# A change to a kernel

A Trainium2 kernel in raw Bass. Each change is traced through the code before it is run; then its result is given, and at the end why.

## The inputs

From the reference program:

~~~python
D_MODEL = 1024
BATCH = 1
SEQ = 256
DEPTH = 2
GRID_W = 64
CTX_LEN = 256
N_MOD = 9
RET_HEADS = 4
RET_DK = 256
RET_DV = 512
RET_CHUNK = 128
ATT_HEADS = 8
ATT_KV_HEADS = 2
ATT_HD = 128
Q_BLOCK = 128
FFN_DIM = 2816
ROPE_THETA = 10000.0
EPS = 1e-6
N_RET = (DEPTH + 1) // 2
N_ATT = DEPTH // 2
ADA_SCALE = 0.5
kernel_name = "hybrid_retention_gqa_macaron_dit"
F32 = jnp.float32
_drawn_inputs = setup_inputs
def setup_inputs(seed: int = 0) -> dict:
    key = jax.random.key(seed)
    ks = jax.random.split(key, 20)
    D = D_MODEL
    nrm = lambda k, shp, fan: jax.random.normal(k, shp, F32) * fan ** -0.5
    ret_in = RET_HEADS * (2 * RET_DK + 2 * RET_DV)
    att_in = (ATT_HEADS + 2 * ATT_KV_HEADS) * ATT_HD
    base = jnp.log(-jnp.log1p(-(2.0 ** (-5.0 - jnp.arange(RET_HEADS, dtype=F32)))))
    return {
        "x": jax.random.normal(ks[0], (BATCH, SEQ, D), F32),
        "c": jax.random.normal(ks[1], (BATCH, D), F32),
        "ctx": jax.random.normal(ks[2], (BATCH, CTX_LEN, D), F32),
        "c_ctx": jax.random.normal(ks[3], (D,), F32),
        "ada_w": nrm(ks[4], (DEPTH, D, N_MOD * D), D) * ADA_SCALE,
        "ada_b": 0.01 * jax.random.normal(ks[5], (DEPTH, N_MOD * D), F32),
        "norm_g": 1.0 + 0.02 * jax.random.normal(ks[6], (DEPTH, 3, D), F32),
        "ffn_w1": nrm(ks[7], (DEPTH, 2, D, 2 * FFN_DIM), D),
        "ffn_w2": nrm(ks[8], (DEPTH, 2, FFN_DIM, D), FFN_DIM),
        "ret_w_in": nrm(ks[9], (N_RET, D, ret_in), D),
        "ret_w_out": nrm(ks[10], (N_RET, RET_HEADS * RET_DV, D), RET_HEADS * RET_DV),
        "ret_decay_f": base[None] + 0.01 * jax.random.normal(ks[11], (N_RET, RET_HEADS), F32),
        "ret_decay_b": base[None] + 0.01 * jax.random.normal(ks[12], (N_RET, RET_HEADS), F32),
        "att_w_qkv": nrm(ks[13], (N_ATT, D, att_in), D),
        "att_w_o": nrm(ks[14], (N_ATT, ATT_HEADS * ATT_HD, D), ATT_HEADS * ATT_HD),
        "att_q_gain": 1.0 + 0.02 * jax.random.normal(ks[15], (N_ATT, ATT_HD), F32),
        "att_k_gain": 1.0 + 0.02 * jax.random.normal(ks[16], (N_ATT, ATT_HD), F32),
        "final_g": 1.0 + 0.02 * jax.random.normal(ks[17], (D,), F32),
    }
def setup_inputs(seed=0):
    import zlib
    import numpy as np
    out = dict(_drawn_inputs(seed))
    spreads = {}
    factors = {'ada_b': 4.237, 'norm_g': 5.705, 'att_q_gain': 8.0, 'att_k_gain': 8.0, 'final_g': 2.869}
    for name, (base, spread) in spreads.items():
        noise = np.random.default_rng([zlib.crc32(name.encode()), seed]).standard_normal(out[name].shape)
        drawn = base * np.exp(spread * noise) if base else spread * noise
        out[name] = __import__('jax').numpy.asarray(drawn.astype(out[name].dtype))
    for name, factor in factors.items():
        out[name] = (out[name] * factor).astype(out[name].dtype)
    return out
~~~

## The kernel

This version passes the check below. Parts that the changes do not touch are left out, as marked.

~~~python
from contextlib import ExitStack
import concourse.bass as bass
from concourse import mybir
F32 = mybir.dt.float32
F32R = mybir.dt.float32r
ALU = mybir.AluOpType
ACT = mybir.ActivationFunctionType
AX_X = mybir.AxisListType.X
P = 128
D = 1024
KD = D // P
LAT = 256
CTX = 256
N = LAT + CTX
# ... lines 15 to 18 left out
RH, RDK, RDV = 4, 256, 512
AH, AKV, AHD = 8, 2, 128
# ... lines 21 to 26 left out
UNITS_FFN = sum(HALVES) + 2 * KD
UNITS_RET_HEAD = 8
U_FFN = {(0, 0): 0}
U_RET = UNITS_FFN
U_FFN[(0, 1)] = U_RET + RH * UNITS_RET_HEAD
U_FFN[(1, 0)] = U_FFN[(0, 1)] + UNITS_FFN
U_GQA = U_FFN[(1, 0)] + UNITS_FFN
# ... lines 34 to 73 left out
class Steps:
# ... lines 75 to 82 left out
    def mark(self, ins):
        ins.then_inc(self.sem, 1)
        self.local += 1
        return self.it * self.per + (self.base + self.local)
def build(nc, x, ctx, vecs, dec, consts, ada_w, units, out):
    stack = ExitStack()
    with stack:
        def sb(name, shape, dt=F32):
            return stack.enter_context(nc.sbuf_tensor(name, shape, dt))
        def sem(name):
            return stack.enter_context(nc.semaphore(name))
# ... lines 94 to 96 left out
        a_hi = sb("a_hi", [P, 15, N], F32R)
        a_lo = sb("a_lo", [P, 15, N], F32R)
# ... lines 99 to 103 left out
        park = sb("park", [P, 8, N])
        tmp = sb("tmp", [P, 2, N])
# ... lines 106 to 118 left out
        lg = sb("lg", [P, 2 * RH])
        dec_row = sb("dec_row", [1, 2 * RH])
        smx, snb, sden, sinv = (band[:, 0, 2 * AH * i:2 * AH * (i + 1)] for i in range(4))
        mark = sb("mark", [P, 1])
        job_diag = [diag, acc[:, :, :].rearrange("p c n -> p (c n)")]
        pair = stack.enter_context(nc.psum_tensor("pair", [P, 2, 2, N], F32))
        ps_s = stack.enter_context(nc.psum_tensor("ps_s", [P, N], F32))
        psx = stack.enter_context(nc.psum_tensor("psx", [P, 3, N], F32))
        ident = cst[:, C_ID:C_ID + P]
        ones = cst[:, C_ONE:C_ONE + P]
        diff = cst[:, C_D:C_D + BAND]
        rcos, rsin = cst[:, C_RC:C_RC + LAT], cst[:, C_RS:C_RS + LAT]
        acos, asin = cst[:, C_AC:C_AC + LAT], cst[:, C_AS:C_AS + LAT]
        vrows = tmp[:, 0, 0:2 * P]
        o_buf, sg_buf = park[:, 0:4, :], park[:, 4:8, :]
        names = """consts_in vecs_in dec_in x_in raw_landed0 raw_landed1 ada_landed0 ada_landed1 acc_half x_sq o_sum pro_acc pro_landed0 pro_landed1 pro_landed2 pro_landed3 pro_landed4 pro_landed5 pro_landed6 pro_landed7
# ... lines 135 to 141 stand in the diff
        ada_landed = [S["ada_landed0"], S["ada_landed1"]]
        pro_landed = [S[f"pro_landed{a}"] for a in range(ADA_PRO)]
        def f32(ap):
            return ap.bitcast(F32)
        pro_slot = [xT[:, 0:4, :].rearrange("p c n -> p (c n)"), raw[:, 0, :], ada[:, :],
                    park[:, 0:4, :].rearrange("p c n -> p (c n)"), xT[:, 4:8, :].rearrange("p c n -> p (c n)"),
                    raw[:, 1, :], raw[:, 1, :], park[:, 4:8, :].rearrange("p c n -> p (c n)")]
        pro_acc = [acc[:, :, :]] + [t.rearrange("p (c n) -> p c n", c=2) for t in (sq[:, :], tmp[:, 0, :], tmp[:, 1, :])]
        block = stack.enter_context(nc.Block())
        @block.sync
        def _(sp):
# ... lines 153 to 157 left out
            def load_ada_half(a, half):
                cols = slice(half * UNIT // 2, (half + 1) * UNIT // 2)
                sp.dma_start(ada[:, cols].unsqueeze(1), ada_w[bass.ds(a, 1), :, cols].rearrange("u p n -> p u n")
                             ).then_inc(ada_landed[half], 16)
            def load_ada(a):
                if isinstance(a, int) and a == ADA_PRO:
# ... lines 164 to 168 left out
                if not (isinstance(a, int) and a == DEPTH * ADA_L - 1):
# ... lines 170 to 179 left out
            xin = park[:, :, :].rearrange("p (t a) n -> p t (a n)", t=4)
# ... lines 181 to 219 left out
        def _(pe):
            mm = nc.tensor.matmul
            def mm3(dst, whi, wlo, xhi, xlo, start, stop):
                mm(dst, wlo, xhi, start=start, stop=False)
                mm(dst, whi, xlo, start=False, stop=False)
                return mm(dst, whi, xhi, start=False, stop=stop)
            def wait_unit(u):
                if not isinstance(u, int) or u > 0:
                    pe.wait_ge(S["pair_free"], u + 1)
# ... lines 229 to 243 left out
            def unit_cols(u, j, width, h0, halfway=None):
                wait_unit(u)
                whi = w_hi[:, j, :].rearrange("p (k c n) -> p k c n", k=KD, c=2)
                wlo = w_lo[:, j, :].rearrange("p (k c n) -> p k c n", k=KD, c=2)
                dst = [pair[:, j, 0, 0:width], pair[:, j, 1, 0:width]]
# ... lines 249 to 256 left out
            def unit_gu(u, j, width, h0):
                wait_unit(u)
                whi = w_hi[:, j, :].rearrange("p (c k n) -> p c k n", c=2, k=KD)
                wlo = w_lo[:, j, :].rearrange("p (c k n) -> p c k n", c=2, k=KD)
# ... lines 261 to 266 left out
            def unit_down(u, j, rows, width, u_gu):
                wait_unit(u)
                for r in range(rows):
                    pe.wait_ge(S["pair_free"], u_gu + r + 3)
# ... lines 271 to 273 left out
            def norm(n, u_prev, tiles, bank=1):
                pe.wait_ge(S["ss_ready"], NSS[n])
# ... lines 276 to 297 left out
            nc.tensor.transpose(psx[:, 0, 0:P], vrows[:, 0:P], ident).then_inc(S["pe_unit"], 1)
# ... lines 299 to 301 left out
            mm(psx[:, 1, 0:2 * RH], ones[0:1, :], dec_row[:, :], start=True, stop=True).then_inc(S["dec_mm"], 1)
# ... lines 303 to 336 left out
            pe.wait_ge(S["ss_ready"], NSS[0])
            rows_sum(ssum, 0, 4, psx[:, 2])
            pro_rows(3).then_inc(S["pro_mm"], 1)
            rows_bcast(psx[:, 1], 0, N)
# ... lines 341 to 343 left out
            def retention(hd):
                U = U_RET + 8 * hd
                h0 = H0[(0, 1)]
                for j in (0, 1):
                    unit_cols(U + j, j, N, h0)
                for j in (2, 3):
                    wait_unit(U + j)
                    whi = w_hi[:, j % 2, :].rearrange("p (k n) -> p k n", k=KD)
                    wlo = w_lo[:, j % 2, :].rearrange("p (k n) -> p k n", k=KD)
                    for t in range(4):
                        dst = pair[:, j % 2, t // 2, (t % 2) * 256:(t % 2 + 1) * 256]
                        for k in range(KD):
                            last = mm3(dst, h_hi[:, k, t * P:(t + 1) * P], h_lo[:, k, t * P:(t + 1) * P],
                                       whi[:, k], wlo[:, k], k == 0, k == KD - 1)
                    last.then_inc(S["pe_unit"], 1)
                pe.wait_ge(S["pair_free"], U + 3 + 1)
                for g in range(3):
                    for kt, q0, qn in ([(2 + g, 0, N)] if g < 2 else [(0, 0, LAT), (1, LAT, LAT)]):
                        for c in range(2):
                            last = mm3(psx[:, g, q0:q0 + qn], a_hi[:, CH_K + c, kt * P:(kt + 1) * P],
                                       a_lo[:, CH_K + c, kt * P:(kt + 1) * P], a_hi[:, CH_Q + c, 0:qn],
                                       a_lo[:, CH_Q + c, 0:qn], c == 0, c == 1)
                    last.then_inc(S["s_mm"], 1)
                unit_cols(U + 4, 0, N, h0)
                pe.wait_ge(S["s_split"], 3 * hd + 3)
                pe.wait_ge(S["pair_free"], U + 5 + 1)
                for e in range(4):
                    bank = psx[:, e % 3]
                    if e == 3:
                        pe.wait_ge(S["o_copied"], 4 * hd + 1)
                    for n, (kt, ch, c0, qn) in enumerate(((2, 0, 0, N), (3, 1, 0, N), (0, 2, 0, LAT), (1, 2, LAT, LAT))):
                        last = mm3(bank[:, 0:qn], a_hi[:, CH_V + kt, e * P:(e + 1) * P],
                                   a_lo[:, CH_V + kt, e * P:(e + 1) * P], a_hi[:, CH_S + ch, c0:c0 + qn],
                                   a_lo[:, CH_S + ch, c0:c0 + qn], n == 0, n == 3)
                    last.then_inc(S["o_mm"], 1)
                wait_unit(U + 5)
                whi = w_hi[:, 1, :].rearrange("p (k c n) -> p k c n", k=KD, c=2)
                wlo = w_lo[:, 1, :].rearrange("p (k c n) -> p k c n", k=KD, c=2)
                for c in range(2):
# ... lines 383 to 389 stand in the diff
                        pe.wait_ge(S["o_sum"], 3 * hd + 3)
                        rows_sum(ssum, S_RET + hd, 4)
                last.then_inc(S["pe_unit"], 1)
                for j in (6, 7):
# ... lines 394 to 408 stand in the diff
            norm(S_NORM[(0, 2)], 0, 4)
            ffn(0, 1, N)
            pe.wait_ge(S["mod_ready"], MODS_NORM[(1, 0)])
            norm(S_NORM[(1, 0)], 0, 4)
            ffn(1, 0, N)
# ... lines 414 to 416 left out
            U = U_GQA
            def job_sum(job):
                pe.wait_ge(S["g_sq"], job + 1)
                pe.wait_ge(S["st_sqrt"], S_GQA + job)
                rows_sum(sq if job % 2 else ssum, S_GQA + job, 4)
            def job_bcast(job):
                if job >= 2:
                    pe.wait_ge(S["kn_norm"], job - 1)
                rows_bcast(psx[:, job % 2], S_GQA + job, N, job_diag[job % 2])
            unit_cols(U, 0, N, h0)
            wait_unit(U + 1)
            whi = w_hi[:, 1, :].rearrange("p (k n) -> p k n", k=KD)
            wlo = w_lo[:, 1, :].rearrange("p (k n) -> p k n", k=KD)
            for t in range(4):
                for k in range(KD):
                    last = mm3(pair[:, 1, t // 2, (t % 2) * 256:(t % 2 + 1) * 256], h_hi[:, k, t * P:(t + 1) * P],
                               h_lo[:, k, t * P:(t + 1) * P], whi[:, k], wlo[:, k], k == 0, k == KD - 1)
# ... lines 434 to 438 left out
            for i in range(4):
                unit_cols(U + 2 + i, i % 2, LAT, h0, None if i == 0 else lambda: job_sum(1 + i))
# ... lines 441 to 443 left out
            def scores(hh):
                g = hh // (AH // AKV)
                pe.wait_ge(S["kn_lo"], 3 + hh // 2)
                if hh >= 2:
                    pe.wait_ge(S["p_exp"], 2 * (hh - 2) + 2)
                else:
                    pe.wait_ge(S["pair_free"], U + 7 + 1)
                for qb in range(2):
                    c0 = (hh % 2) * LAT + qb * P
                    last = mm3(pair[:, hh % 2, qb], a_hi[:, CH_GQ + hh // 2, c0:c0 + P],
                               a_lo[:, CH_GQ + hh // 2, c0:c0 + P], a_hi[:, g], a_lo[:, g], True, True)
                    last.then_inc(S["sc_mm"], 1)
# ... lines 456 to 461 stand in the diff
                        last = nc.tensor.transpose(psx[:, kt // 2, (kt % 2) * LAT + qb * P:(kt % 2) * LAT + (qb + 1) * P],
                                                   park[:, 2 * (hh % 2) + qb, kt * P:(kt + 1) * P], ident)
                last.then_inc(S["pt_mm"], 1)
            scores(0)
            job_bcast(5)
            scores(1)
            transposes(0)
            for hh in range(AH):
                g = hh // (AH // AKV)
                if hh + 2 < AH:
# ... lines 472 to 474 left out
                for kt in range(4):
                    pe.wait_ge(S["pt_lo"], 2 * hh + kt // 2 + 1)
                    vt = (kt % 2) * 256 + g * P
                    last = mm3(psx[:, 2, 0:LAT], a_hi[:, CH_GV + kt // 2, vt:vt + P], a_lo[:, CH_GV + kt // 2, vt:vt + P],
                               a_hi[:, CH_GP + kt // 2, (kt % 2) * LAT:(kt % 2 + 1) * LAT],
                               a_lo[:, CH_GP + kt // 2, (kt % 2) * LAT:(kt % 2 + 1) * LAT], kt == 0, kt == 3)
                last.then_inc(S["oT_mm"], 1)
                if hh + 1 < AH:
                    transposes(hh + 1)
            for i in range(4):
                j = i % 2
                wait_unit(U + 6 + i)
                whi = w_hi[:, j, :].rearrange("p (k c n) -> p k c n", k=KD, c=2)
                wlo = w_lo[:, j, :].rearrange("p (k c n) -> p k c n", k=KD, c=2)
                for k in range(KD):
                    pe.wait_ge(S["oT_lo"], k + 1)
                    src = (CH_GO + k // 2, (k % 2) * LAT)
                    for c in range(2):
                        last = mm3(pair[:, j, c, 0:LAT], whi[:, k, c], wlo[:, k, c],
                                   a_hi[:, src[0], src[1]:src[1] + LAT], a_lo[:, src[0], src[1]:src[1] + LAT],
# ... lines 495 to 499 left out
            for d in range(KD):
                pe.wait_ge(S["fin_ready"], d + 1)
                for t in range(2):
                    last = nc.tensor.transpose(pair[:, t, d // 4, (d % 4) * P:(d % 4 + 1) * P],
                                               tmp[:, d % 2, t * P:(t + 1) * P], ident)
                last.then_inc(S["fin_tr"], 1)
        @block.scalar
        def _(act):
            fn = nc.scalar.activation
            def split_hi(base, it, off, mul=2, size=UNIT):
                slot = off % 2
                act.wait_ge(raw_landed[slot], it * (8 * mul) + 16 * ((base + off) // 2 + 1))
                v = it * mul + (base + off)
                if not isinstance(v, int) or v >= 2:
                    act.wait_ge(S["pe_unit"], v)
                fn(w_hi[:, slot, 0:size], raw[:, slot, 0:size], ACT.Copy).then_inc(S["hi_ready"], 1)
# ... lines 516 to 522 stand in the diff
                if split is not None:
                    split_hi(split - 1, 0, 1)
                act.wait_ge(S["st_sum"], n + 1)
                fn(sd[:, 0:width // P], bank[:, 8:8 + width // P], ACT.Sqrt, scale=1.0 / D, bias=EPS
                   ).then_inc(S["st_sqrt"], 1)
                if l is None:
# ... lines 529 to 531 left out
                def affine(d):
# ... lines 533 to 535 left out
                    for cond in range(width // 256):
                        cols = slice(cond * 256, (cond + 1) * 256)
                        last = fn(full[:, d % 2, cols], tmp[:, d % 2, cols], ACT.Identity,
                                  scale=aff[:, d, cond:cond + 1], bias=modT[:, q0 + d, cond:cond + 1])
                    last.then_inc(S["n_full"], 1)
                for d in range(KD):
                    affine(d)
                    act.wait_ge(S["n_full"], h0 + d + 1)
                    fn(h_hi[:, d, 0:width], full[:, d % 2, 0:width], ACT.Copy).then_inc(S["n_hi"], 1)
            def ffn(l, f, width):
# ... lines 546 to 548 left out
                for half, rows in enumerate(HALVES):
                    with act.Fori(0, rows // 2) as it:
                        for j in range(2):
# ... lines 552 to 554 left out
                            fn(tmp[:, j, 0:width], pair[:, j, 0, 0:width], ACT.Silu).then_inc(S["silu_ready"], 1)
                            act.wait_ge(S["u_ready"], gg + 1)
                            fn(a_hi[:, bass.ds(2 * it + j, 1), 0:width], full[:, j:j + 1, 0:width], ACT.Copy
# ... lines 558 to 562 left out
                    def dbody(it, last_body=False):
                        for j in range(2):
                            if half and not (isinstance(it, int) and 2 * it + j == 0):
# ... lines 566 to 582 left out
            fn(lg[:, :], psx[:, 1, 0:2 * RH], ACT.Exp).then_inc(S["dec_exp"], 1)
            for d in range(KD):
# ... lines 585 to 587 left out
                fn(xT[:, d, :], pair[:, (d % 4) // 2, d % 2], ACT.Copy).then_inc(S["x_up"], 1)
                if d:
                    act.wait_ge(S["x_up"], d)
                    square_x(d - 1, (d - 1) % 2, 0, N, None)
            act.wait_ge(S["x_up"], KD)
            square_x(KD - 1, 1, 0, N, None)
            split_hi(0, 0, 0)
            nc.scalar.preload_act_table(ACT.Sqrt)
            norm(0, 0, 0, N, 1, psx[:, 2])
            ffn(0, 0, N)
            norm(1, 0, 1, N, U_RET + 1)
            def retention(hd):
                U = U_RET + 8 * hd
                for j in range(8):
                    if j < 2:
                        ch, sc = (CH_Q, 1.0) if j == 0 else (CH_K, RDK ** -0.5)
                        act.wait_ge(S["pe_unit"], U + (j + 1) + 1)
                        fn(a_hi[:, ch:ch + 2, LAT:N], pair[:, j % 2, :, LAT:N], ACT.Copy, scale=sc
                           ).then_inc(S["q_ctx_hi"], 1)
                        act.wait_ge(S["rot_ready"], 2 * hd + (j + 1))
                        fn(a_hi[:, ch:ch + 2, 0:LAT], full[:, j, :].rearrange("p (c n) -> p c n", c=2), ACT.Copy, scale=sc
                           ).then_inc(S["q_lat_hi"], 1)
                    elif j < 4:
                        if j == 2:
                            act.wait_ge(S["e_pre"], 4 * hd + 4)
                            fn(o_buf[:, :, 0:BAND], o_buf[:, :, 0:BAND], ACT.Exp).then_inc(S["e_exp"], 1)
                        act.wait_ge(S["pe_unit"], U + (j + 1) + 1)
                        fn(a_hi[:, CH_V:CH_V + 4, (j - 2) * 256:(j - 1) * 256],
                           pair[:, j % 2, :, :].rearrange("p b (t n) -> p (b t) n", t=2), ACT.Copy
                           ).then_inc(S["v_hi"], 1)
                        if j == 3:
                            for g in range(3):
                                act.wait_ge(S["ms_ready"], 3 * hd + (g + 1))
                                fn(a_hi[:, CH_S + g, :], tmp[:, g % 2, :], ACT.Copy).then_inc(S["ms_hi"], 1)
                    elif j < 6:
                        if j == 5:
                            for e in range(4):
                                act.wait_ge(S["o_copied"], 4 * hd + (e + 1))
                                if e == 0:
                                    fn(ssum[:, :], o_buf[:, 0, :], ACT.Square).then_inc(S["o_sq"], 1)
                                    continue
                                if e == 3:
                                    act.wait_ge(S["o_sum"], 3 * hd + 1)
                                fn(full[:, e % 2, :], o_buf[:, e, :], ACT.Square).then_inc(S["o_sq"], 1)
# ... lines 632 to 649 stand in the diff
            ffn(1, 0, N)
            norm(S_NORM[(1, 1)], 1, 1, N, U_GQA + 1)
            U = U_GQA
            def job_square(job):
                if job >= 2:
                    act.wait_ge(S["st_sum"], S_GQA + job - 1)
                fn((sq if job % 2 else ssum)[:, :], park[:, job, :], ACT.Square).then_inc(S["g_sq"], 1)
            def root(job):
                act.wait_ge(S["st_sum"], S_GQA + job + 1)
                act.wait_ge(S["st_diag"], S_GQA + job)
                fn(sd[:, :], ps_s[:, 8:12], ACT.Sqrt, scale=1.0 / AHD, bias=EPS).then_inc(S["st_sqrt"], 1)
            def job_swap(job):
                w = (1 if job < 2 else 2) * LAT
                act.wait_ge(S["kn_norm"], job + 1)
                fn(tmp[0:P // 2, 0, 0:w], full[P // 2:P, job % 2, 0:w], ACT.Copy)
                fn(tmp[P // 2:P, 0, 0:w], full[0:P // 2, job % 2, 0:w], ACT.Copy).then_inc(S["kn_swap"], 1)
            def job_hi(job):
                act.wait_ge(S["kn_ready"], job + 1)
                fn(a_hi[:, job if job < 2 else CH_GQ + job - 2, :], full[:, job % 2, :], ACT.Copy
                   ).then_inc(S["kn_hi"], 1)
            act.wait_ge(S["pe_unit"], U + 2)
            fn(park[:, 0:2, :], pair[:, 0, :, :], ACT.Copy).then_inc(S["pair_free"], 1)
            act.wait_ge(S["pair_free"], U + 3)
            job_square(0)
            job_square(1)
            split_hi(U, 0, 2)
# ... lines 676 to 680 left out
            act.wait_ge(S["pe_unit"], U + 3)
            fn(a_hi[:, CH_GV:CH_GV + 2, :], pair[:, 1, :, :], ACT.Copy).then_inc(S["gv_hi"], 1)
            split_hi(U, 0, 3)
            act.wait_ge(S["pair_free"], U + 4)
            for i in range(4):
                job = 2 + i
                act.wait_ge(S["pe_unit"], U + 3 + i + 1)
                fn(park[:, job, :].rearrange("p (c n) -> p c n", c=2), pair[:, i % 2, :, 0:LAT], ACT.Copy
                   ).then_inc(S["pair_free"], 1)
                act.wait_ge(S["pair_free"], U + 5 + i)
                job_square(job)
                if i:
                    job_swap(job - 1)
                split_hi(U, 0, 4 + i)
                root(job)
# ... lines 696 to 715 stand in the diff
                if hh + 2 < AH:
                    probs(hh + 2, 0)
                    probs(hh + 2, 1)
            nc.scalar.preload_act_table(ACT.Sqrt)
            for i in range(4):
                if i < 3:
                    split_hi(U, 0, 8 + i)
                for d in (2 * i, 2 * i + 1):
                    square_x(d, d % 2, SS_GQA, LAT, U + 9 + i)
# ... lines 725 to 728 left out
        def _(dve):
            V = nc.vector
            step = Steps(S["dve_step"])
            def after(value):
                dve.wait_ge(S["dve_step"], value)
# ... lines 734 to 737 left out
            def ada_sum(a, half):
# ... lines 739 to 743 left out
                for k in range(half * KD // 2, (half + 1) * KD // 2):
                    for cond in range(2):
                        s = sT[:, k, cond:cond + 1]
                        if k == 0:
                            ins = V.tensor_scalar(acc[:, cond, :], w[:, k], s, None, ALU.mult)
                        else:
                            if k % (KD // 2):
                                after(ready[cond])
                            ins = V.scalar_tensor_tensor(out=acc[:, cond, :], in0=w[:, k], scalar=s,
                                                         in1=acc[:, cond, :], op0=ALU.mult, op1=ALU.add)
                        if (k + 1) % (KD // 2) == 0 and cond == 1:
                            ins.then_inc(S[("acc_half", "acc_ready")[half]], 1)
                        else:
                            ready[cond] = step.mark(ins)
            def ada_end(a):
                ada_out(a)
                if not (isinstance(a, int) and a == DEPTH * ADA_L - 1):
# ... lines 761 to 763 left out
                V.tensor_tensor(modT[:, bass.ds(2 * a, 2), :], ps_s[:, 0:4].rearrange("p (c o) -> p c o", o=2),
                                vecT[:, bass.ds(2 * a, 2)].unsqueeze(2).to_broadcast([P, 2, 2]), ALU.add
                                ).then_inc(S["mod_ready"], 1)
            ADA_STEPS = 2 * KD - 2
            def zero_sums():
# ... lines 769 to 775 stand in the diff
            def norm_rstd(n, width, dst=diag):
                tiles = width // P
                dve.wait_ge(S["st_sqrt"], n + 1)
                r = step.mark(V.reciprocal(rs[:, 0:tiles], sd[:, 0:tiles]))
                after(r)
                for t in range(tiles):
                    last = V.tensor_scalar(dst[:, t * P:(t + 1) * P], ident, rs[:, t:t + 1], None, ALU.mult)
                last.then_inc(S["st_diag"], 1)
            def norm(n, l, third, width, split=None):
# ... lines 785 to 788 left out
                V.scalar_tensor_tensor(out=aff[:, :, :], in0=modT[:, q0 + KD:q0 + 2 * KD, :], scalar=1.0,
                                       in1=vecT[:, g0:g0 + KD].unsqueeze(2).to_broadcast([P, KD, 2]),
                                       op0=ALU.add, op1=ALU.mult)
# ... lines 792 to 797 left out
                def t(d):
                    V.tensor_tensor(tmp[:, d % 2, 0:width], xT[:, d, 0:width], psx[:, 1, 0:width], ALU.mult
# ... lines 800 to 810 left out
            def gates(l, m, factor):
                q = (l * NMOD + m) * KD
                after(step.mark(V.tensor_scalar(gate[:, :, :], modT[:, q:q + KD, :], factor, None, ALU.mult)))
            def add_x(d, src, width, done):
                dd = bass.ds(d, 1)
                for cond in range(width // 256):
                    cols = slice(cond * 256, (cond + 1) * 256)
                    ins = V.scalar_tensor_tensor(out=xT[:, dd, cols], in0=src[:, cols].unsqueeze(1),
                                                 scalar=gate[:, dd, cond], in1=xT[:, dd, cols],
                                                 op0=ALU.mult, op1=ALU.add)
                if done:
                    ins.then_inc(S["pair_free"], 1)
            def ffn(l, f, width):
                u = U_FFN[(l, f)]
                g = G_FFN[(l, f)]
                for half, rows in enumerate(HALVES):
                    def body(it, a0):
                        for j in range(2):
# ... lines 829 to 838 left out
                            V.tensor_tensor(a_lo[:, cc, 0:width], full[:, j:j + 1, 0:width],
                                            f32(a_hi[:, cc, 0:width]), ALU.subtract).then_inc(S["pair_free"], 1)
# ... lines 841 to 887 left out
            V.tensor_copy(vecT[:, :], psx[:, 0, 0:ROWS]).then_inc(S["vec_up"], 1)
            zero_sums()
            def pro_sum(i):
# ... lines 891 to 894 left out
                for k in range(KD):
                    for cond in range(2):
# ... lines 897 to 899 left out
                        else:
                            after(ready[cond])
                            ins = V.scalar_tensor_tensor(out=pro_acc[i][:, cond, :], in0=w[:, k], scalar=s,
# ... lines 903 to 911 left out
            V.tensor_scalar(lg[:, :], lg[:, :], -1.0, None, ALU.mult).then_inc(S["pair_free"], 2)
# ... lines 913 to 929 left out
            def add_o_square(hd, e):
                dve.wait_ge(S["o_sq"], 4 * hd + (e + 1))
# ... lines 932 to 934 left out
            def retention(hd):
                U = U_RET + 8 * hd
                for j in range(8):
                    p = j % 2
                    if j < 2:
# ... lines 940 to 951 left out
                        for cols, src, name in ((slice(LAT, N), pair[:, p, :, LAT:N], "q_ctx_hi"),
# ... lines 953 to 955 left out
                            ins = V.scalar_tensor_tensor(out=a_lo[:, ch:ch + 2, cols], in0=src, scalar=sc,
                                                         in1=f32(a_hi[:, ch:ch + 2, cols]), op0=ALU.mult,
                                                         op1=ALU.subtract)
                        ins.then_inc(S["pair_free"], 1)
                    elif j < 4:
                        if j == 2:
                            lf, lb = lg[:, bass.ds(hd, 1)], lg[:, bass.ds(hd + RH, 1)]
                            V.tensor_scalar(o_buf[:, 0, 0:BAND], diff, 0.0, lf, ALU.max, ALU.mult).then_inc(S["e_pre"], 1)
                            V.tensor_scalar(tmp[:, 0, 0:BAND], diff, -1.0, 0.0, ALU.mult, ALU.max)
                            v = step.mark(V.tensor_scalar(tmp[:, 1, 0:BAND], diff, -1.0, float(LAT), ALU.mult, ALU.add))
                            V.tensor_scalar(o_buf[:, 2, 0:BAND], diff, float(LAT), lf, ALU.add, ALU.mult).then_inc(S["e_pre"], 1)
                            after(v)
                            V.tensor_scalar(o_buf[:, 1, 0:BAND], tmp[:, 0, 0:BAND], lb, None, ALU.mult).then_inc(S["e_pre"], 1)
                            V.tensor_scalar(o_buf[:, 3, 0:BAND], tmp[:, 1, 0:BAND], lb, None, ALU.mult).then_inc(S["e_pre"], 1)
                            dve.wait_ge(S["e_exp"], hd + 1)
                            dve.wait_ge(S["e_pre"], 4 * hd + 4)
                            V.scalar_tensor_tensor(out=tmp[:, 0, 0:BAND], in0=diff, scalar=0.0, in1=o_buf[:, 0, 0:BAND],
                                                   op0=ALU.is_ge, op1=ALU.mult)
                            v = step.mark(V.scalar_tensor_tensor(out=tmp[:, 1, 0:BAND], in0=diff, scalar=0.0,
                                                                 in1=o_buf[:, 1, 0:BAND], op0=ALU.is_le, op1=ALU.mult))
                            V.tensor_tensor(band[:, 1, :], o_buf[:, 2, 0:BAND], o_buf[:, 3, 0:BAND], ALU.add)
                            after(v)
                            step.mark(V.tensor_tensor(band[:, 0, :], tmp[:, 0, 0:BAND], tmp[:, 1, 0:BAND], ALU.add))
                        dve.wait_ge(S["v_hi"], 2 * hd + (j - 1))
                        cols = slice((j - 2) * 256, (j - 1) * 256)
                        V.tensor_tensor(a_lo[:, CH_V:CH_V + 4, cols],
                                        pair[:, p, :, :].rearrange("p b (t n) -> p (b t) n", t=2),
                                        f32(a_hi[:, CH_V:CH_V + 4, cols]), ALU.subtract).then_inc(S["pair_free"], 1)
                        if j == 3:
                            after(band_step(step))
                            near, far = band[:, 0], band[:, 1]
                            lo_, hi_ = slice(P, BAND), slice(0, LAT)
                            def masked(g):
# ... lines 989 to 991 left out
                                V.tensor_tensor(tmp[:, g % 2, 0:LAT], psx[:, g, 0:LAT], m0, ALU.mult)
                                V.tensor_tensor(tmp[:, g % 2, LAT:N], psx[:, g, LAT:N], m1, ALU.mult
                                                ).then_inc(S["ms_ready"], 1)
                            def masked_lo(g):
                                dve.wait_ge(S["ms_hi"], 3 * hd + (g + 1))
                                dve.wait_ge(S["ms_ready"], 3 * hd + (g + 1))
                                V.tensor_tensor(a_lo[:, CH_S + g, :], tmp[:, g % 2, :], f32(a_hi[:, CH_S + g, :]),
# ... lines 999 to 1006 left out
                    elif j == 4:
                        dve.wait_ge(S["sg_ready"], 2 * hd + 1)
                        V.memset(mark[:, :], 0.0).then_inc(S["pair_free"], 1)
                    elif j == 5:
                        for e in range(4):
                            dve.wait_ge(S["o_mm"], 4 * hd + (e + 1))
                            V.tensor_copy(o_buf[:, e, :], psx[:, e % 3]).then_inc(S["o_copied"], 1)
# ... lines 1014 to 1041 stand in the diff
                            add_x((j - 6) * 4 + i, src, N, i == 3)
# ... lines 1043 to 1056 stand in the diff
            ffn(1, 0, N)
            norm(S_NORM[(1, 1)], 1, 1, N, U_GQA + 1)
            U = U_GQA
            def job_rstd(job):
                norm_rstd(S_GQA + job, N, job_diag[job % 2])
            def job_lo(job):
                ch = job if job < 2 else CH_GQ + job - 2
                dve.wait_ge(S["kn_hi"], job + 1)
                dve.wait_ge(S["kn_ready"], job + 1)
                V.tensor_tensor(a_lo[:, ch, :], full[:, job % 2, :], f32(a_hi[:, ch, :]), ALU.subtract
                                ).then_inc(S["kn_lo"], 1)
            def job_rotate(job):
                gain, halves = (ROW_KG, 1) if job < 2 else (ROW_QG, 2)
                buf, sin_part = full[:, job % 2, :], ada[:, 0:N]
                if job >= 2:
                    dve.wait_ge(S["kn_lo"], job - 1)
                dve.wait_ge(S["st_bcast"], S_GQA + job + 1)
                V.scalar_tensor_tensor(out=buf, in0=park[:, job, :], scalar=vecT[:, gain:gain + 1],
                                       in1=psx[:, job % 2, :], op0=ALU.mult, op1=ALU.mult).then_inc(S["kn_norm"], 1)
                dve.wait_ge(S["kn_norm"], job + 1)
                if job:
                    dve.wait_ge(S["kn_ready"], job)
                for c in range(halves):
                    cs = slice(c * LAT, (c + 1) * LAT)
                    step.mark(V.tensor_tensor(tmp[:, 1, cs], buf[:, cs], acos, ALU.mult))
                if job:
                    job_lo(job - 1)
                dve.wait_ge(S["kn_swap"], job + 1)
                for c in range(halves):
                    cs = slice(c * LAT, (c + 1) * LAT)
                    v = step.mark(V.tensor_tensor(sin_part[:, cs], tmp[:, 0, cs], asin, ALU.mult))
                after(v)
                w = halves * LAT
                V.tensor_tensor(buf[:, 0:w], tmp[:, 1, 0:w], sin_part[:, 0:w], ALU.add).then_inc(S["kn_ready"], 1)
            split_lo(U + 2, 0)
# ... lines 1092 to 1096 left out
            V.tensor_tensor(a_lo[:, CH_GV:CH_GV + 2, :], pair[:, 1, :, :], f32(a_hi[:, CH_GV:CH_GV + 2, :]), ALU.subtract
                            ).then_inc(S["pair_free"], 1)
            split_lo(U + 3, 1)
            for i in range(4):
                if i:
                    job_rotate(1 + i)
# ... lines 1103 to 1141 stand in the diff
                if i:
                    split_lo(U + 7 + i, (i + 1) % 2)
                    for d in (2 * i - 2, 2 * i - 1):
                        add_square(d, d % 2, SS_GQA, LAT)
                dve.wait_ge(S["pe_unit"], U + 7 + i + 1)
                for c in range(2):
                    add_x(2 * i + c, pair[:, i % 2, c], LAT, c == 1)
            for d in (KD - 2, KD - 1):
                add_square(d, d % 2, SS_GQA, LAT)
# ... lines 1151 to 1153 left out
            dve.wait_ge(S["st_bcast"], S_FIN + 1)
            for d in range(KD):
                if d >= 2:
                    dve.wait_ge(S["fin_tr"], d - 1)
                V.scalar_tensor_tensor(out=tmp[:, d % 2, 0:LAT], in0=xT[:, d, 0:LAT], scalar=vecT[:, ROW_FG + d:ROW_FG + d + 1],
                                       in1=psx[:, 1, 0:LAT], op0=ALU.mult, op1=ALU.mult).then_inc(S["fin_ready"], 1)
# ... lines 1160 to 1169 stand in the diff
    import numpy as np
    units = np.zeros((U_END, P, UNIT), np.float32)
    def put(u, block):
        units[u, :, :block.shape[0] * block.shape[2]] = block.transpose(1, 0, 2).reshape(P, -1)
    for (l, f), u in U_FFN.items():
# ... lines 1175 to 1185 left out
    for hd in range(RH):
        cols = (RDK * hd, D + RDK * hd, 2 * D + RDV * hd, 2 * D + RDV * hd + 256,
                4 * D + RDV * hd, 4 * D + RDV * hd + 256)
        for j, c in enumerate(cols):
            put(U_RET + 8 * hd + j, win[:, :, c:c + 256])
        for j in range(2):
            put(U_RET + 8 * hd + 6 + j, wout[4 * hd:4 * hd + 4, :, j * 512:(j + 1) * 512])
# ... lines 1193 to 1197 left out
def shape_constants():
# ... lines 1199 to 1204 left out
    quarter = AHD // 4
# ... lines 1206 to 1235 left out
~~~

## The check

Each version is built for the chip and then run in the instruction-level simulator with its race detector on. The run must end, and the outputs must be finite and agree with the reference within bounds. A version can fail by a data race, a semaphore race, a deadlock, NaN or inf, wrong values, a read of memory that it has not written, or a refusal by the build. The simulator fills memory that was never written with NaN and refuses most reads of bytes that still belong to an earlier tile.

## Change 1, to the kernel above

~~~diff
--- before.py
+++ after.py
@@ -135,7 +135,7 @@
             vec_tr vec_up mod_up x_tr x_up dec_mm dec_exp silu_c s_rdy pro_mm hi_ready lo_ready pe_unit pair_free acc_ready
             ada_mm mod_ready silu_ready u_ready u_hi xsq ss_ready st_sum st_sqrt st_diag st_bcast t_ready n_full n_hi
             h_ready dve_step q_ctx_hi rot_ready q_lat_hi v_hi e_pre e_exp s_mm ms_ready ms_hi s_split o_mm
-            o_copied o_sq sg_ready og_ready og_hi og_lo g_sq kn_norm kn_swap kn_ready kn_hi kn_lo sc_mm nb_ready p_exp p_ready
+            o_copied o_sq sg_ready og_ready og_hi og_lo g_sq kn_norm kn_swap kn_ready kn_hi kn_lo sc_mm nb_ready inv_ready p_exp p_ready
             pt_mm pt_hi pt_lo oT_mm oT_hi oT_lo fin_ready fin_tr fin_copied out_done gv_hi""".split()
         S = {n: sem(n) for n in names}
         raw_landed = [S["raw_landed0"], S["raw_landed1"]]
@@ -383,7 +383,7 @@
                     for k in range(KD):
                         last = mm3(pair[:, 1, c], whi[:, k, c], wlo[:, k, c], h_hi[:, k], h_lo[:, k],
                                    k == 0, k == KD - 1)
-                        if c == 1 and k == 3:
+                        if c == 1 and k == 2:
                             pe.wait_ge(S["o_copied"], 4 * hd + 4)
                             rows_bcast(psx[:, 1], S_RET + hd, N)
                     if c == 0:
@@ -394,15 +394,17 @@
                     wait_unit(U + j)
                     whi = w_hi[:, j % 2, :].rearrange("p (k n) -> p k n", k=4)
                     wlo = w_lo[:, j % 2, :].rearrange("p (k n) -> p k n", k=4)
-                    for i in range(4):
-                        dst = (pair[:, j % 2, 0], pair[:, j % 2, 1], psx[:, 0], psx[:, 2])[i]
-                        if i == 2:
-                            pe.wait_ge(S["o_copied"], 4 * hd + 4)
-                            pe.wait_ge(S["pair_free"], U + (j + 1) + 1)
-                        for k in range(4):
+                    banks = (pair[:, j % 2, 0], pair[:, j % 2, 1], psx[:, 0], psx[:, 2])
+                    if j == 6:
+                        pe.wait_ge(S["o_copied"], 4 * hd + 4)
+                    for k, i in ([(k, i) for k in range(4) for i in range(4)] if j == 6 else
+                                 [(k, i) for i in range(4) for k in range(4)]):
+                        if j == 6:
                             pe.wait_ge(S["og_lo"], 4 * hd + (k + 1))
-                            last = mm3(dst, whi[:, k, i * P:(i + 1) * P], wlo[:, k, i * P:(i + 1) * P],
-                                       a_hi[:, k], a_lo[:, k], k == 0, k == 3)
+                        elif (k, i) == (0, 2):
+                            pe.wait_ge(S["pair_free"], U + 9)
+                        last = mm3(banks[i], whi[:, k, i * P:(i + 1) * P], wlo[:, k, i * P:(i + 1) * P],
+                                   a_hi[:, k], a_lo[:, k], k == 0, k == 3)
                     last.then_inc(S["pe_unit"], 1)
             with pe.Fori(0, RH) as hd:
                 retention(hd)
@@ -456,6 +458,8 @@
             def transposes(hh):
                 if hh:
                     pe.wait_ge(S["pt_lo"], 2 * hh)
+                else:
+                    pe.wait_ge(S["kn_norm"], 6)
                 for qb in range(2):
                     pe.wait_ge(S["p_ready"], 2 * hh + qb + 1)
                     for kt in range(4):
@@ -516,7 +520,7 @@
             def square_x(d, slot, ss, width, wait):
                 if wait is not None:
                     act.wait_ge(S["pair_free"], wait)
-                if ss or d >= 2:
+                if not isinstance(ss, int) or ss or d >= 2:
                     act.wait_ge(S["ss_ready"], d + (ss - 1))
                 fn(full[:, slot:slot + 1, 0:width], xT[:, bass.ds(d, 1), 0:width], ACT.Square).then_inc(S["x_sq"], 1)
             def norm(n, l, third, width, split=None, bank=ps_s):
@@ -632,18 +636,24 @@
                             act.wait_ge(S["st_sum"], S_RET + 1 + hd)
                             fn(sd[:, :], ps_s[:, 8:12], ACT.Sqrt, scale=1.0 / RDV, bias=EPS
                                ).then_inc(S["st_sqrt"], 1)
+                            for e in range(2):
+                                act.wait_ge(S["og_ready"], 4 * hd + (e + 1))
+                                fn(a_hi[:, e, :], tmp[:, e % 2, :], ACT.Copy).then_inc(S["og_hi"], 1)
                         act.wait_ge(S["pe_unit"], U + (j + 1) + 1)
                         fn(sg_buf[:, 2 * (j - 4):2 * (j - 3), :], pair[:, j % 2, :, :], ACT.Silu
                            ).then_inc(S["sg_ready"], 1)
                         if j == 5:
-                            for e in range(4):
+                            for e in range(2, 4):
                                 act.wait_ge(S["og_ready"], 4 * hd + (e + 1))
                                 fn(a_hi[:, e, :], tmp[:, e % 2, :], ACT.Copy).then_inc(S["og_hi"], 1)
+                    elif j == 7:
+                        for d in range(4):
+                            square_x(d, d % 2, 4 * hd + SS_RET, N, U + 9)
                     split_hi(U_RET, hd, j + 2, 8)
             with act.Fori(0, RH) as hd:
                 retention(hd)
-            for d in range(KD):
-                square_x(d, d % 2, SS_RET, N, U_RET + 8 * RH + 1 + d // 4)
+            for d in range(4, KD):
+                square_x(d, d % 2, SS_RET + 4 * (RH - 1), N, U_RET + 8 * RH + 2)
             norm(S_NORM[(0, 2)], 0, 2, N)
             ffn(0, 1, N)
             norm(S_NORM[(1, 0)], 1, 0, N, U_FFN[(1, 0)] + 1)
@@ -696,20 +706,29 @@
                 if i:
                     job_hi(job - 1)
             def probs(hh, qb):
-                act.wait_ge(S["nb_ready"], 2 * hh + qb + 1)
+                act.wait_ge(S["nb_ready"], hh + 1)
                 n = 2 * hh + qb
                 fn(park[:, 2 * (hh % 2) + qb, :], pair[:, hh % 2, qb], ACT.Exp, bias=snb[:, n:n + 1],
                    scale=AHD ** -0.5, accum_out=sden[:, n:n + 1]).then_inc(S["p_exp"], 1)
+            def scale(hh):
+                act.wait_ge(S["inv_ready"], hh + 1)
+                for qb in range(2):
+                    n = 2 * hh + qb
+                    pb = park[:, 2 * (hh % 2) + qb, :]
+                    fn(pb, pb, ACT.Copy, scale=sinv[:, n:n + 1]).then_inc(S["p_ready"], 1)
             probs(0, 0)
             probs(0, 1)
+            probs(1, 0)
+            probs(1, 1)
+            scale(0)
             job_swap(5)
             job_hi(5)
-            probs(1, 0)
-            probs(1, 1)
             for hh in range(AH):
                 act.wait_ge(S["pt_mm"], hh + 1)
                 for b in range(2):
                     fn(a_hi[:, CH_GP + b, :], psx[:, b], ACT.Copy).then_inc(S["pt_hi"], 1)
+                if hh + 1 < AH:
+                    scale(hh + 1)
                 act.wait_ge(S["oT_mm"], hh + 1)
                 fn(a_hi[:, CH_GO + hh // 2, (hh % 2) * LAT:(hh % 2 + 1) * LAT], psx[:, 2, 0:LAT], ACT.Copy
                    ).then_inc(S["oT_hi"], 1)
@@ -769,7 +788,7 @@
                 after(step.mark(V.memset(ssum[:, :], 0.0)))
             def add_square(d, slot, ss, width):
                 dve.wait_ge(S["x_sq"], d + (ss + 1))
-                if ss or d:
+                if not isinstance(ss, int) or ss or d:
                     dve.wait_ge(S["ss_ready"], d + ss)
                 V.tensor_tensor(ssum[:, 0:width], ssum[:, 0:width], full[:, slot, 0:width], ALU.add
                                 ).then_inc(S["ss_ready"], 1)
@@ -1014,28 +1033,40 @@
                             if e >= 2:
                                 add_o_square(hd, e - 1)
                         add_o_square(hd, 3)
+                        dve.wait_ge(S["o_copied"], 4 * hd + 4)
+                        for e in range(2):
+                            v = step.mark(V.tensor_tensor(o_buf[:, e, :], o_buf[:, e, :], sg_buf[:, e, :], ALU.mult))
                         norm_rstd(S_RET + hd, N)
+                        after(v)
                         dve.wait_ge(S["st_bcast"], S_RET + 1 + hd)
-                        dve.wait_ge(S["o_copied"], 4 * hd + 4)
-                        for e in range(4):
-                            v = step.mark(V.tensor_tensor(o_buf[:, e, :], o_buf[:, e, :], psx[:, 1], ALU.mult))
-                        dve.wait_ge(S["sg_ready"], 2 * hd + 2)
-                        V.memset(mark[:, :], 0.0).then_inc(S["pair_free"], 1)
-                        after(v)
                         def og(e):
-                            V.tensor_tensor(tmp[:, e % 2, :], o_buf[:, e, :], sg_buf[:, e, :], ALU.mult
+                            V.tensor_tensor(tmp[:, e % 2, :], o_buf[:, e, :],
+                                            psx[:, 1] if e < 2 else sg_buf[:, e, :], ALU.mult
                                             ).then_inc(S["og_ready"], 1)
-                        og(0)
-                        for e in range(4):
-                            if e in (1, 2):
-                                dve.wait_ge(S["og_lo"], 4 * hd + e)
-                            if e < 3:
-                                og(e + 1)
+                        def og_lo(e):
                             dve.wait_ge(S["og_hi"], 4 * hd + (e + 1))
                             dve.wait_ge(S["og_ready"], 4 * hd + (e + 1))
                             V.tensor_tensor(a_lo[:, e, :], tmp[:, e % 2, :], f32(a_hi[:, e, :]), ALU.subtract
                                             ).then_inc(S["og_lo"], 1)
+                        og(0)
+                        og(1)
+                        for e in range(2, 4):
+                            v = step.mark(V.tensor_tensor(o_buf[:, e, :], o_buf[:, e, :], psx[:, 1], ALU.mult))
+                        og_lo(0)
+                        og_lo(1)
+                        dve.wait_ge(S["sg_ready"], 2 * hd + 2)
+                        V.memset(mark[:, :], 0.0).then_inc(S["pair_free"], 1)
+                        after(v)
+                        dve.wait_ge(S["og_lo"], 4 * hd + 2)
+                        og(2)
+                        og(3)
+                        og_lo(2)
+                        og_lo(3)
                     else:
+                        if j == 7:
+                            zero_sums()
+                            for d in range(4):
+                                add_square(d, d % 2, 4 * hd + SS_RET, N)
                         dve.wait_ge(S["pe_unit"], U + (j + 1) + 1)
                         for i in range(4):
                             src = (pair[:, p, 0], pair[:, p, 1], psx[:, 0], psx[:, 2])[i]
@@ -1043,14 +1074,13 @@
                     split_lo(U + (j + 2), j % 2)
             def band_step(s):
                 return s.it * s.per + (s.base + s.local)
-            RET_STEPS = 2 * 2 + 3 + 1 + 4
+            RET_STEPS = 2 * 2 + 3 + 1 + 4 + 1
             with dve.Fori(0, RH) as hd:
                 step.enter(hd, RET_STEPS)
                 retention(hd)
             step.leave(RH)
-            zero_sums()
-            for d in range(KD):
-                add_square(d, d % 2, SS_RET, N)
+            for d in range(4, KD):
+                add_square(d, d % 2, SS_RET + 4 * (RH - 1), N)
             norm(S_NORM[(0, 2)], 0, 2, N)
             ffn(0, 1, N)
             norm(S_NORM[(1, 0)], 1, 0, N, U_FFN[(1, 0)] + 1)
@@ -1103,39 +1133,34 @@
                 job_rstd(2 + i)
                 split_lo(U + 4 + i, i % 2)
             def peak(hh):
-                for qb in range(2):
-                    n = 2 * hh + qb
-                    dve.wait_ge(S["sc_mm"], n + 1)
-                    v = step.mark(V.reduce_max(smx[:, n:n + 1], pair[:, hh % 2, qb], AX_X))
-                    after(v)
-                    V.tensor_scalar(snb[:, n:n + 1], smx[:, n:n + 1], -AHD ** -0.5, None, ALU.mult
-                                    ).then_inc(S["nb_ready"], 1)
+                dve.wait_ge(S["sc_mm"], 2 * hh + 2)
+                n = slice(2 * hh, 2 * hh + 2)
+                v = step.mark(V.reduce_max(smx[:, n], pair[:, hh % 2, :, :], AX_X))
+                after(v)
+                V.tensor_scalar(snb[:, n], smx[:, n], -AHD ** -0.5, None, ALU.mult).then_inc(S["nb_ready"], 1)
+            def sums(hh):
+                dve.wait_ge(S["p_exp"], 2 * hh + 2)
+                n = slice(2 * hh, 2 * hh + 2)
+                V.reciprocal(sinv[:, n], sden[:, n]).then_inc(S["inv_ready"], 1)
             peak(0)
+            peak(1)
+            sums(0)
             job_rotate(5)
             job_lo(5)
-            def scale(hh):
-                for qb in range(2):
-                    n = 2 * hh + qb
-                    dve.wait_ge(S["p_exp"], n + 1)
-                    v = step.mark(V.reciprocal(sinv[:, n:n + 1], sden[:, n:n + 1]))
-                    after(v)
-                    pb = park[:, 2 * (hh % 2) + qb, :]
-                    V.tensor_scalar(pb, pb, sinv[:, n:n + 1], None, ALU.mult).then_inc(S["p_ready"], 1)
-            scale(0)
-            peak(1)
+            sums(1)
             for hh in range(AH):
                 for b in range(2):
                     dve.wait_ge(S["pt_hi"], 2 * hh + b + 1)
                     V.tensor_tensor(a_lo[:, CH_GP + b, :], psx[:, b], f32(a_hi[:, CH_GP + b, :]), ALU.subtract
                                     ).then_inc(S["pt_lo"], 1)
-                if hh + 1 < AH:
-                    scale(hh + 1)
                 if hh + 2 < AH:
                     peak(hh + 2)
                 dve.wait_ge(S["oT_hi"], hh + 1)
                 cs = slice((hh % 2) * LAT, (hh % 2 + 1) * LAT)
                 V.tensor_tensor(a_lo[:, CH_GO + hh // 2, cs], psx[:, 2, 0:LAT], f32(a_hi[:, CH_GO + hh // 2, cs]),
                                 ALU.subtract).then_inc(S["oT_lo"], 1)
+                if hh + 2 < AH:
+                    sums(hh + 2)
             gates(1, 5, 1.0)
             zero_sums()
             for i in range(4):
@@ -1160,10 +1185,10 @@
             dve.wait_ge(S["fin_tr"], KD)
             for t in range(2):
                 V.tensor_copy(park[:, 2 * t:2 * t + 2, :], pair[:, t, :, :]).then_inc(S["fin_copied"], 1)
-NSS = {0: 8, 1: 16, 6: 24, 7: 32, 8: 40, 15: 48, 16: 56}
+NSS = {0: 8, 1: 16, 6: 36, 7: 44, 8: 52, 15: 60, 16: 68}
 H0 = {(0, 0): 0, (0, 1): 8, (0, 2): 16, (1, 0): 24, (1, 1): 32, (1, 2): 40}
-SS0 = {(0, 0): 8, (0, 1): 24, (1, 0): 32, (1, 1): 48}
-SS_RET, SS_GQA = 16, 40
+SS0 = {(0, 0): 8, (0, 1): 36, (1, 0): 44, (1, 1): 60}
+SS_RET, SS_GQA = 16, 52
 MODS_NORM = {(0, 0): 0, (0, 1): 28, (0, 2): 28, (1, 0): 50, (1, 1): 64, (1, 2): 64}
 MODS_AT = {(0, 0): 12, (0, 1): 28, (1, 0): 62, (1, 1): 64}
 def packed_units(w1, w2, ret_in, ret_out, qkv, wo):
~~~

### Trace

1. Hunks in order.
 - names: adds semaphore `inv_ready`.
 - PE unit 5: `rows_bcast` into psx bank 1 moves from k==3 to k==2.
 - PE units 6/7: unit 6 becomes k-major over four banks with `og_lo` waits per k; unit 7 stays i-major with a `pair_free` wait.
 - PE `transposes(0)`: waits `kn_norm` 6.
 - `square_x`/`add_square`: accept a symbolic `ss`.
 - ACT retention: og_hi 0,1 precede the second Silu; squares of x 0..3 enter j==7 of each head (`full`, `x_sq`).
 - ACT GQA: `nb_ready` per head; `scale` moves to ACT (`park`, `p_ready`).
 - DVE retention: gate order changed (`o_buf`, `tmp`); `zero_sums` and adds in j==7; RET_STEPS +1.
 - DVE GQA: paired `peak`, new `sums`.
 - Constants NSS, SS0, SS_GQA.

2. Meaning of `pair_free`. The `lg` negation adds 2, and `wait_unit(u)` asks for u+1, so unit u finished means u+3. Thus U+9 is unit 6 finished and U+10 is unit 7 finished. `pe_unit` starts at 1 with the vector transpose, so unit u finished is u+2.

3. Unit 5. `rows_bcast` waits `o_copied` 4hd+4, so e==1 has left psx bank 1. The group open at that moment is in pair[1,1], another bank. Does the earlier stall form a cycle? DVE reaches `norm_rstd` after o_mm, o_sq and the root on ACT; ACT performs that root before its og_ready wait and before the unit 5 Silu. `rows_sum` is issued at the end of c==0, ahead of the broadcast. Nothing in that chain needs unit 5 complete.

4. DVE j==5. `o_buf[e] *= sg_buf[e]` for e=0,1: sg chunks 0,1 come from unit 4, and DVE waited `sg_ready` 2hd+1 at j==4. Could ACT still be squaring `o_buf`? `add_o_square(hd, 3)` waits `o_sq` 4hd+4, so no. `o_copied` 4hd+4 covers the read of its own copies. `after(v)` precedes `og(0)`, which multiplies by psx bank 1 after `st_bcast`. Then o_buf 2,3 are multiplied by psx bank 1; `after(v)` and `sg_ready` 2hd+2 precede `og(2)`. tmp slot 0 is reused by `og(2)` after `og_lo` 4hd+2, which itself followed og_hi 1 and 2. Products: each e gets o·sg·rstd once, so values agree up to rounding.

5. ACT j==5. It waits og_ready 1,2 (they need st_bcast, which PE issues inside unit 5), then unit 5, Silu, then og_ready 3,4. DVE `og_lo(0)` needs og_hi 1, issued before Silu; DVE waits sg_ready only afterwards. The chain is acyclic.

6. Unit 6. Banks pair[0,0], pair[0,1], psx 0, psx 2 are four distinct 2 KiB banks, each N=512 fp32. Does interleaving break accumulation? The Trainium skill's PSUM page says `first_mm` clears only the bank containing the output, so k==0 in one bank leaves the others intact. The removed wait on U+8 guarded psx 0 and 2 at j==6; their last readers are the e=3 and e=2 copies, covered by `o_copied` 4hd+4. pair[0] is covered by `wait_unit(U+6)`, unit 4 finished. psx 1 is not written here. a_hi k is written before og_lo k+1. In unit 7 at (0,2), i-major, PE waits U+9, so unit 6's `add_x` reads of psx 0 and 2 are over. Next head's psx 1 write waits U+8+4, far later.

7. Squares in j==7, head 0: ss=16. ACT waits U+9, so xT 0..3 are updated; d=0 waits ss_ready 15, d=3 waits 18. DVE zeroes ssum, then waits x_sq 17..20. ssum's PE reader ended before `st_sqrt`, which `norm_rstd` awaited. Head 1: ss=20, d=0 waits 19, which is d=2 of head 0 added: same slot 0. Head 3: ss=28; after the loop d=4 waits ss_ready 31 and U_RET+34, unit 7 of the last head; sums continue to 36. NSS[6]=36 and every later constant rises by 12.
 Does ACT overwrite `full` under another reader? The o-square reads on DVE precede U+9. Does the next head's rotation overwrite `full` early? DVE's own adds awaited x_sq, and before it writes `full` the rotation waits on `dve_step` for a DVE result issued after those adds. The next `ssum` Square on ACT waits `o_copied` of the new head, a later DVE increment; the skill states VectorE's queue as strict FIFO, and several waited DVE results lie between.

8. Cycle at j==7? ACT squares need unit 6's add_x. DVE j==6 then does split_lo(U+8), needing ACT's j==6 split, which needs only unit 6 on PE. DVE adds run before waiting for unit 7; PE unit 7 needs U+9 only. Closed.

9. Steps per head: rotation 4, j==2 gives 3, norm_rstd 1, o_buf 2+2, zero_sums 1. RET_STEPS is 4+3+1+4+1=13, equal.

10. GQA opening. PE: scores(0), job_bcast(5), scores(1), transposes(0). DVE: peak(0) sc_mm 2, peak(1) sc_mm 4, sums(0) p_exp 2, job_rotate(5). ACT: probs 0, probs 1 (nb_ready 2), scale(0) (inv_ready 1), job_swap(5) (kn_norm 6). scores(1) needs kn_lo 3 and U+8; job_rotate(4) already gave kn_lo 4. No loop arises. Was p_ready formerly the proof that psx 1 was free? Yes, since scale followed job_rotate(5) on DVE; the new `kn_norm` 6 wait replaces it. probs(1) overwrites park 2,3: nb_ready 2 follows DVE's reads of jobs 2 and 3.

11. Loop. hh=0: ACT scale(1) needs sums(1), issued before DVE's loop. DVE peak(2) needs scores(2), which needs p_exp 2. sums(2) needs probs(2), after oT_hi 1, after pt_lo 2. Middle hh=3: scale(4) needs inv_ready 5 from DVE hh=2. Last hh=7 has no scale, peak or sums; inv_ready ends at 8. probs(hh+2) rewrites park after pt_mm hh+1. In-place scale reads Exp's output: inv_ready follows p_exp 2hh+2, so that same-engine read is ordered, and sden's accumulators too.

12. Operands. reduce_max over [P,2,512] along X gives [P,2], matching smx[:, n]; both pair banks lie in PSUM, and the skill's advanced page allows a read of several banks. reciprocal on [P,2] is SBUF. Copy with a [P,1] scale: the skill's ScalarE page allows scale as a per-partition pointer. Columns of sden and sinv are written before being read.

13. Forecast: no fault found. The riskiest new access is transposes(0) writing psx 1, closed by `pe.wait_ge(S["kn_norm"], 6)`; residual doubt rests on omitted lines. A pass is expected.

Verdict before the run: it passes the check (chance of passing: 88 in 100).

### Result

The version passed the check.

## Why change 1 passed

A near version failed with a data race:

~~~text
PsumBankConflict: PSUM bank conflict (core 0): PE WRITE(psx) and the earlier DVE READ(psx) both use PSUM bank 6, partitions 0-31, and nothing orders them: the earlier instruction is DVE instruction #2094 and engine PE is only synchronized with DVE instructions through #2093.
[cut]
~~~

From that version to this one:

~~~diff
--- before.py
+++ after.py
@@ -459,4 +459,6 @@
                 if hh:
                     pe.wait_ge(S["pt_lo"], 2 * hh)
+                else:
+                    pe.wait_ge(S["kn_norm"], 6)
                 for qb in range(2):
                     pe.wait_ge(S["p_ready"], 2 * hh + qb + 1)
~~~

The easiest place to break was `transposes(0)`, whose `kt` 2 and 3 write psx index 1. `job_bcast(5)` fills that same bank, and `job_rotate(5)` reads it on DVE as `in1=psx[:, job % 2, :]`, incrementing `kn_norm` to 6. Before the change, DVE ran `scale(0)` after `job_rotate(5)`, so `p_ready` also proved that the read was over. Now DVE runs `sums(0)` before `job_rotate(5)` and ACT's `scale(0)` raises `p_ready`, so of DVE's work `p_ready` proves only that through the reciprocal. The line `pe.wait_ge(S["kn_norm"], 6)` restores the order.

The near version differs by that `else` branch alone. Its message names a PE write to psx against an earlier DVE read in bank 6, with PE synchronized through #2093 and the read at #2094. Counting 2 KiB banks, `pair` takes 0 to 3, `ps_s` 4 and psx 5 to 7, so bank 6 is psx index 1. #2093 is likely the `sums(0)` reciprocal and #2094 the `kn_norm` multiply next on DVE; the message names neither line. The deciding rule is in the Trainium skill's PSUM page and the message: two engines on one bank and quadrant must be ordered.

On a chip. No chip run of this version is shown, and a pass in the simulator leaves that open.

The trace in hindsight. The forecast was right. Step 10 decided it: it saw that `p_ready` had been the proof for psx 1 and that `kn_norm` 6 replaces it; step 13 ranked this access riskiest, and the near version's message confirms it. Recounted: 13 DVE steps per head, 36 sums after retention, 8 `inv_ready` increments. Step 8's "PE unit 7 needs U+9 only" rests partly on left-out lines of `wait_unit`; the printed one asks U+8, which U+9 implies. Step 7's last sentence leans on queue order without naming the DVE results between. The pass settles, for the simulator, the doubts about cycles, the interleaved groups in unit 6 and the two-bank `reduce_max`.

To carry over. When work that raises a semaphore moves to another engine or ahead of other work, list every earlier read that the semaphore also proved finished, and check that each later writer of those PSUM banks is still ordered after that read.
